# A change to a kernel

A Trainium2 kernel in Tile. Each change is traced through the code before it is run; then its result is given, and at the end why.

## The inputs

From the reference program:

~~~python
D_MODEL = 2048
BATCH = 1
SEQ = 256
DEPTH = 1
GRID_W = 64
CTX_LEN = 256
EPS = 1e-6
ATT_HEADS = 16
ATT_KV_HEADS = 4
ATT_GROUP = ATT_HEADS // ATT_KV_HEADS
ATT_HEAD_DIM = 128
ATT_WIDTH = ATT_HEADS * ATT_HEAD_DIM
ATT_KV_WIDTH = ATT_KV_HEADS * ATT_HEAD_DIM
WINDOW = 128
Q_BLOCK = 128
ROPE_BASE = 10000.0
HG_HEADS = 16
HG_EXPAND = 128
HG_HEAD_V = 128
HG_FDIM = HG_HEADS * HG_EXPAND
HG_VDIM = HG_HEADS * HG_HEAD_V
CHUNK = 64
LB_REST_INIT = 1.5
N_BRANCH = 2
OFF_ATT_Q = 0
OFF_ATT_K = OFF_ATT_Q + ATT_WIDTH
OFF_ATT_V = OFF_ATT_K + ATT_KV_WIDTH
OFF_ATT_G = OFF_ATT_V + ATT_KV_WIDTH
OFF_HG_Q = OFF_ATT_G + ATT_WIDTH
OFF_HG_FF = OFF_HG_Q + HG_FDIM
OFF_HG_FB = OFF_HG_FF + HG_FDIM
OFF_HG_I = OFF_HG_FB + HG_FDIM
OFF_HG_G = OFF_HG_I + HG_VDIM
OFF_MERGE = OFF_HG_G + HG_VDIM
IN_COLS = OFF_MERGE + N_BRANCH * D_MODEL
kernel_name = 'hybrid_hgrn2_swa_sink_block'
_drawn_inputs = setup_inputs
def setup_inputs(seed: int = 0) -> dict:
    key = jax.random.key(seed)
    ks = jax.random.split(key, 17)
    f32 = jnp.float32
    nrm = lambda k, shape: jax.random.normal(k, shape, dtype=f32)
    return {
        'x': nrm(ks[0], (BATCH, SEQ, D_MODEL)),
        'c': nrm(ks[1], (BATCH, D_MODEL)),
        'ctx': nrm(ks[2], (BATCH, CTX_LEN, D_MODEL)),
        'c_ctx': nrm(ks[3], (D_MODEL,)),
        'w_ada': nrm(ks[4], (DEPTH, D_MODEL, 3 * D_MODEL)) * (0.5 * D_MODEL ** -0.5),
        'b_ada': nrm(ks[5], (DEPTH, 3 * D_MODEL)) * 0.02,
        'norm_gain': 1.0 + 0.02 * nrm(ks[6], (DEPTH, D_MODEL)),
        'w_in': nrm(ks[7], (DEPTH, D_MODEL, IN_COLS)) * D_MODEL ** -0.5,
        'b_merge': nrm(ks[8], (DEPTH, N_BRANCH, D_MODEL)) * 0.02,
        'lb_logits_fwd': (0.1 * nrm(ks[9], (DEPTH + 1, HG_FDIM))).at[-1].add(LB_REST_INIT),
        'lb_logits_bwd': (0.1 * nrm(ks[10], (DEPTH + 1, HG_FDIM))).at[-1].add(LB_REST_INIT),
        'hgrn_norm_gain': 1.0 + 0.02 * nrm(ks[11], (DEPTH, HG_VDIM)),
        'w_o_hgrn': nrm(ks[12], (DEPTH, HG_VDIM, D_MODEL)) * HG_VDIM ** -0.5,
        'sink_logits': nrm(ks[13], (DEPTH, ATT_HEADS)) * 0.5,
        'w_o_attn': nrm(ks[14], (DEPTH, ATT_WIDTH, D_MODEL)) * ATT_WIDTH ** -0.5,
        'w_out': nrm(ks[15], (DEPTH, D_MODEL, D_MODEL)) * D_MODEL ** -0.5,
        'final_norm_gain': 1.0 + 0.02 * nrm(ks[16], (D_MODEL,)),
    }
def setup_inputs(seed=0):
    import zlib
    import numpy as np
    out = dict(_drawn_inputs(seed))
    spreads = {}
    factors = {'ctx': 6.502,
     'c_ctx': 3.121,
     'b_ada': 5.965,
     'norm_gain': 8.0,
     'b_merge': 21.596,
     'lb_logits_fwd': 2.936,
     'lb_logits_bwd': 2.984,
     'hgrn_norm_gain': 39.943,
     'sink_logits': 8.0,
     'final_norm_gain': 8.418}
    for name, (base, spread) in spreads.items():
        noise = np.random.default_rng([zlib.crc32(name.encode()), seed]).standard_normal(out[name].shape)
        drawn = base * np.exp(spread * noise) if base else spread * noise
        out[name] = jnp.asarray(drawn.astype(out[name].dtype))
    for name, factor in factors.items():
        out[name] = (out[name] * factor).astype(out[name].dtype)
    return out
~~~

## The kernel

This version passes the check below. Parts that the changes do not touch are left out, as marked.

~~~python
from contextlib import ExitStack
import concourse.bass as bass
import concourse.tile as tile
from concourse import mybir
from concourse._compat import with_exitstack
F32 = mybir.dt.float32
F32R = mybir.dt.float32r
U8 = mybir.dt.uint8
AF = mybir.ActivationFunctionType
ALU = mybir.AluOpType
PSUM = bass.MemoryType.PSUM
P = 128
D = 2048
T = 256
KT = D // P
HD = 128
EPS = 1e-6
NEG = -3.0e38
PRIO = 100000
C_Q, C_K, C_V, C_G = 0, 2048, 2560, 3072
C_HQ, C_FF, C_FB, C_HI, C_HG = 5120, 7168, 9216, 11264, 13312
C_MA, C_MB = 15360, 17408
K_ID = 0
K_COS = 128
K_SIN = K_COS + 2 * HD
K_TRI = K_SIN + 2 * HD
K_END = K_TRI + 2 * P
LEVELS = (1, 2, 4, 8, 16)
@with_exitstack
def block_kernel(ctx: ExitStack, tc: tile.TileContext, x, c, cx, c_ctx, w_ada, b_ada, norm_gain, w_in,
# ... lines 31 to 33 left out
    def pl(name, bufs=1, **kw):
        return tc.tile_pool(name=name, bufs=bufs, **kw)
    few = ctx.enter_context(pl("few", side="right"))
    fp = ctx.enter_context(pl("fp", side="right"))
    pad = ctx.enter_context(pl("pad"))
    base = ctx.enter_context(pl("base"))
    wp = ctx.enter_context(pl("wp"))
    pj = ctx.enter_context(pl("pj", 4, space=PSUM))
    ps = ctx.enter_context(pl("ps", 1, space=PSUM))
    dram = ctx.enter_context(pl("dram", space=bass.MemoryType.DRAM))
    def row_bcast(src, n):
        return bass.AP(src.tensor, src.offset, [[0, P], [1, n]])
    def wload(w, row0, nk, col0, ncol, rp=None):
        raw = (rp or wp).tile([P, 1024], F32, tag="raw", name="raw", bufs=8 if rp else 4)
        rv = raw[:, : len(col0) * nk * ncol].rearrange("p (g k c) -> p g k c", g=len(col0), k=nk)
        for g, co in enumerate(col0):
            nc.sync.dma_start(rv[:, g], w[row0: row0 + nk * P, co: co + ncol].rearrange("(k p) c -> p k c", p=P))
        return raw, rv
    def wchunk(w, row0, nk, col0, ncol):
        cl = col0 if isinstance(col0, tuple) else (col0,)
        raw, rv = wload(w, row0, nk, cl, ncol)
        h = wp.tile([P, 1024], F32R, tag="wh", name="wh", bufs=3)
        lo = wp.tile([P, 1024], F32R, tag="wl", name="wl", bufs=3)
# ... lines 57 to 67 left out
    def bank(name="pj"):
        return pj.tile([P, 512], F32, tag="pj", name=name)
    def proj_tok_g(w, col0, src, toks):
        banks = [bank() for _ in toks]
        for k0 in range(0, KT, 2):
            h, lo = wchunk(w, k0 * P, 2, col0, 512)
            for i, t in enumerate(toks):
                for j in range(2):
                    mm3(banks[i], src(k0 + j, t), (h[:, j, :], lo[:, j, :]), k0 + j == 0, k0 + j == KT - 1)
            yield len(toks) * 6 * 512
        return banks
    def result(g):
        while True:
            try:
                next(g)
            except StopIteration as e:
                return e.value
    def proj_tok(*a):
        return result(proj_tok_g(*a))
    def proj_col_chunk(banks, ch, k0, ntok, nk=4, j0=0):
        h, lo = ch
        for i in range(2):
            cs = slice(i * P, (i + 1) * P)
# ... lines 91 to 94 left out
    def proj_col_g(w, col0):
        banks = [bank() for _ in range(2)]
        for k0 in range(0, KT, 4):
            proj_col_chunk(banks, wchunk(w, k0 * P, 4, col0, 256), k0, 512)
            yield 24 * 512
        return banks
    def proj_col_x_g(w, col0):
        banks = [bank() for _ in range(2)]
        for k0 in range(0, KT, 4):
            h, lo = wchunk(w, k0 * P, 4, col0, 256)
            for i in range(2):
                cs_ = slice(i * P, (i + 1) * P)
                for j in range(4):
                    kt = k0 + j
                    def both():
                        pe.matmul(banks[i].rearrange("p (a t) -> p a t", a=2), h[:, j, cs_], xHL[:, :, kt, :T],
                                  start=kt == 0, stop=kt == KT - 1)
                    if kt == 0:
                        both()
                    pe.matmul(banks[i][:, :T], lo[:, j, cs_], xH[:, kt, :T], start=False, stop=False)
                    if kt:
                        both()
            yield 24 * T
        return banks
# ... lines 119 to 123 left out
    cs = few.tile([P, K_END], F32, name="cs")
# ... lines 125 to 129 left out
    xHL = base.tile([P, 2, KT, 512], F32R, tag="xHL", name="xHL")
    xH, xL = xHL[:, 0], xHL[:, 1]
    cols = pad.tile([P, P], F32, name="cols")
    lbc = pad.tile([P, 4, 16], F32, name="lbc")
# ... lines 134 to 137 left out
    def rstd_of(ss, n, rs):
        w = ss.shape[1]
        pool.tensor_scalar(rs, ss, 1.0 / n, EPS, op0=ALU.mult, op1=ALU.add)
        pool.tensor_tensor(rs, rs, mhalf[:, :w], op=ALU.pow)
    def x_st(kt, t):
        sl = slice(t * P, (t + 1) * P)
        return xH[:, kt, sl], xL[:, kt, sl]
    def gate_chunk(acc, g, k0):
        wr = wload(w_ada, k0 * P, 2, (4096 + 512 * g,), 512)[1][:, 0]
        for j in range(2):
            cc = cg[:, k0 + j: k0 + j + 1]
            if k0 + j == 0:
                dve.tensor_scalar(acc, wr[:, j, :], cc, None, op0=ALU.mult)
            else:
                dve.scalar_tensor_tensor(acc, wr[:, j, :], cc, acc, op0=ALU.mult, op1=ALU.add)
    def gate_end(acc, g):
        tq = ps.tile([P, 512], F32, tag="o" if g == 2 else "tp", name="tqg")
        for q in range(4):
            pe.transpose(tq[:, q * P: (q + 1) * P], acc[:, q * P: (q + 1) * P], ident)
        red = pad.tile([P, 4], F32, tag="redg", name="redg")
        dve.tensor_reduce(red, tq.rearrange("p (q k) -> p q k", q=4), mybir.AxisListType.X, ALU.add)
        gv = gcol[:, 4 * g: 4 * g + 4]
        dve.tensor_tensor(gv, red, gv, op=ALU.add)
    def forget(banks, d, h0, F):
        for i in range(2):
            sg = base.tile([P, 512], F32, tag="sm", name="sg", bufs=3)
            act.activation(sg, banks[i], AF.Sigmoid)
            dve.tensor_scalar(F[:, i, :], sg, lbc[:, 2 + d, h0 + i: h0 + i + 1],
                              lbc[:, d, h0 + i: h0 + i + 1], op0=ALU.mult, op1=ALU.add)
# ... lines 167 to 172 stand in the diff
        mod = st.tile([P, 2, KT, 2], F32, name="mod")
        rows = st.tile([48, P], F32, name="rows")
        rows2 = st.tile([80, P], F32, name="rows2")
        crow = st.tile([48, P], F32, name="crow")
        csig = st.tile([32, P], F32, name="csig")
        ssx = st.tile([P, 4], F32, name="ssx")
        ssy = st.tile([P, 4, 4], F32, name="ssy")
        rsx = st.tile([P, 4], F32, name="rsx")
        st.tile([P, 416], F32, name="space")
        X = st.tile([P, 4, D], F32, name="X")
        rv = lambda a: a.rearrange("(r p) -> r p", p=P)
        with tc.high_priority(3 * PRIO):
            for i in range(4):
                nc.sync.dma_start(X[:, i, :], (x if i < 2 else cx)[(i % 2) * P: (i % 2 + 1) * P, :])
            nc.scalar.dma_start(cs[:, :P], cst[:, :P])
            nc.gpsimd.dma_start(crow[0:16, :], c.rearrange("o (r p) -> (o r) p", p=P))
            nc.gpsimd.dma_start(crow[16:32, :], rv(c_ctx))
            nc.gpsimd.dma_start(crow[32:48, :], rv(b_ada[4096:6144]))
            act.activation(csig, crow[:32], AF.Sigmoid)
            dve.tensor_tensor(crow[:32], csig, crow[:32], op=ALU.mult)
            tp = ps.tile([P, 512], F32, tag="tp", name="tp")
            pe.transpose(tp[:, :48], crow, ident[:48, :48])
            dve.tensor_copy(gcol, tp[:, 32:48])
            dve.tensor_copy(cg, tp[:, 0:16])
            pool.memset(cT, 0.0)
            dve.tensor_copy(cT[:, :, 0:2], tp[:, :32].rearrange("p (i k) -> p k i", i=2))
        nc.gpsimd.dma_start(rows[0:32, :], b_ada[0:4096].rearrange("(r p) -> r p", p=P))
        nc.gpsimd.dma_start(rows[32:48, :], rv(norm_gain))
        tp = ps.tile([P, 512], F32, tag="tp", name="tp")
        pe.transpose(tp[:, :48], rows, ident[:48, :48])
        dve.tensor_copy(cols[:, :48], tp[:, :48])
        dve.tensor_scalar(cols[:, 16:32], cols[:, 16:32], 1.0, None, op0=ALU.add)
        dgx = base.tile([P, 512], F32, tag="bb", name="dgx", bufs=2)
        ones = base.tile([P, 512], F32, tag="bb", name="onesx", bufs=2)[:, :P]
        pool.memset(ones, 1.0)
        rsb = fp.tile([P, 2, 512], F32, tag="acc", name="rsb")[:, 0, :]
        def turn_x(i):
            for n in range(4):
                junk = base.tile([P, 512], F32, tag="sm", name="junk", bufs=3)
# ... lines 212 to 231 left out
            pr_ = ps.tile([P, 512], F32, tag="al2", name="prs")
# ... lines 233 to 235 left out
        def modulation(k, n):
            w = n * P
            pa = ps.tile([P, 512], F32, tag="al1", name="pa")
            for k0 in range(0, KT, 4):
                rv_ = st.tile([P, 2, 4, 256], F32, tag="raw", name="raw", bufs=4)[:, :, :, :w]
                for s_ in range(2):
                    src = w_ada[k0 * P: (k0 + 4) * P, s_ * D + k * P: s_ * D + k * P + w]
# ... lines 243 to 247 left out
            part = base.tile([P, 512], F32, tag="bb", name="part", bufs=2)
# ... lines 249 to 254 left out
            tq = ps.tile([P, 512], F32, tag="tp", name="tq")
# ... lines 256 to 269 left out
        def modulate(kt, between=None, behind=None):
            xm = base.tile([P, 512], F32, tag="sm", name="xm", bufs=3)
            with tc.high_priority(2 * PRIO):
                for i, m in enumerate(halves(xm)):
                    xv_ = X[:, 2 * i: 2 * i + 2, kt * P: (kt + 1) * P]
                    ts = slice(i * T, (i + 1) * T)
                    sh = mod[:, 0, kt, i: i + 1]
# ... lines 277 to 280 left out
                for i in range(2):
                    ts = slice(i * T, (i + 1) * T)
                    sh = mod[:, 0, kt, i: i + 1]
# ... lines 284 to 288 left out
            tb = ps.tile([P, 512], F32, tag="tp", name="tp")
# ... lines 290 to 304 left out
        def first_highs(u, n):
            tg, nb = FIRST[u % 3]
            f = [wp.tile([P, 1024], F32R, tag=tg_, name=tg_, bufs=3)[:, : n * 512] for tg_ in ("wh", "wl")]
# ... lines 308 to 316 left out
        def first_pieces(first, u, k, n):
            for kt in range(k, k + n):
                last = kt == KT - 1
                parts = [[], [], []]
                for b in range(3):
                    h, lo = chunks[u][b]
# ... lines 323 to 348 left out
            idle = ps.tile([P, 512], F32, tag="tp", name="idle")
# ... lines 350 to 352 left out
        with tc.manual_schedule(engines={mybir.EngineType.PE, mybir.EngineType.SP}):
# ... lines 354 to 359 left out
        with tc.manual_schedule(engines={mybir.EngineType.PE, mybir.EngineType.SP, mybir.EngineType.Activation,
                                         mybir.EngineType.DVE}):
# ... lines 362 to 371 left out
            rest(16)
            first = [(bank(), bank()), (bank(), bank()),
                     tuple(ps.tile([P, 512], F32, tag=tg, name="pf") for tg in ("o", "al2"))]
            plan = {0: 2, 2: 3, 3: 9}
            for u, (k, n) in enumerate(UNITS):
                lows = first_highs(u, n)
                modulate(k, *lows)
                for kt in range(k + 1, k + n):
                    modulate(kt)
                after = iter(())
                if u + 1 < len(UNITS):
                    after = modulation(*UNITS[u + 1])
                if u == 3:
                    bounds()
                for i, _ in enumerate(first_pieces(first, u, k, n)):
                    take(after, plan.get(i, 0))
# ... lines 388 to 403 stand in the diff
        if late is not None:
            pool.tensor_copy(bb[:, 0:1], late)
        nc.gpsimd.dma_start(bb, row_bcast(b_merge[row: row + 1, n * 512: (n + 1) * 512], 512))
        return bb
    hp = ctx.enter_context(pl("hg", reuse_waits="tile"))
    bH = hp.tile([P, KT, T], F32R, name="bH")
    bL = hp.tile([P, KT, T], F32R, name="bL")
    zero = few.tile([P, 1], F32, name="zero")
    pool.memset(zero, 0.0)
    zeros = zero.to_broadcast([P, T])
    def pair(g, p, grp, F, banks_q):
        h0 = 4 * g + 2 * p
        v, vc, _ = grp
        A = hp.tile([P, 4, 512], F32, tag="A", name="A")
        X2 = hp.tile([P, 2048], F32, tag="X2", name="X2")
        E = X2[:, :1024].rearrange("p (d h t) -> p d h t", d=2, h=2)
        qk = hp.tile([P, 2, 512], F32, tag="qk", name="qk")
        qT, ksum = qk[:, 0, :], qk[:, 1, :]
        Kmt = hp.tile([P, 2, 512], F32, tag="Km", name="Kmt")
        def v3(ap):
            return ap.rearrange("p (h t) -> p h t", h=2)
        for i in range(2):
            pool.memset(E[:, 0, i, T - 1: T], 1.0)
            pool.memset(E[:, 1, i, 0:1], 1.0)
            fa = F[0][:, i, T + 1: 512]
            ea = E[:, 0, i, 0: T - 1]
            rev = lambda a: bass.AP(a.tensor, a.offset + T - 2, [list(a.ap[0]), [-1, T - 1]])
            dve.tensor_tensor_scan(rev(ea), rev(fa), zeros[:, : T - 1], 1.0, ALU.mult, ALU.add)
            dve.tensor_tensor_scan(E[:, 1, i, 1:T], F[1][:, i, T: 511], zeros[:, : T - 1], 1.0, ALU.mult, ALU.add)
        for d in range(2):
            dve.scalar_tensor_tensor(E[:, d], F[d][:, :, T:512], -1.0, E[:, d], op0=ALU.add, op1=ALU.mult)
        for d in range(2):
            act.activation(v3(A[:, 3 * d, :]), F[d][:, :, 0:T], AF.Identity, scale=-1.0, bias=1.0)
        for i in range(2):
            qs = halves_sum(banks_q[i], "sm", 3)
            qi = qT[:, i * T: (i + 1) * T]
            act.activation(qi, qs, AF.Sigmoid)
            dve.tensor_tensor(qi, qi, qs, op=ALU.mult)
# ... lines 442 to 452 left out
        def copies(b):
            for slots, a in ((kslot, 0), (qslot, 1)):
                if b in slots:
                    dst, src = slots[b], mix(a, 3 - 2 * a, 0, 512, b)
# ... lines 457 to 464 left out
        def level(al, c0, b):
            n = 64 if b == 64 else 32
            for a in range(4):
                for g in range(4):
# ... lines 469 to 471 left out
                    if b == 0:
                        ky, mv = ksum[:, s0: s0 + 32], qT[:, t0: t0 + 32]
                    elif b in qslot:
                        ky, mv = cut(kslot[b], s0, 32), cut(qslot[b], t0, n)
                    else:
                        ky = cut(kslot[b], s0, 32)
                        o = o.rearrange("p (n two b) -> p n two b", two=2, b=b)
                        mv = mix(1, 1, t0, n, b)
                    pe.matmul(o, ky, mv, start=True, stop=True, tile_position=(0, 32 * g))
        def keep(al, c0, b):
# ... lines 482 to 487 left out
            src = al[:, c0: c0 + P].rearrange("p (a b) -> p a b", a=4)
# ... lines 489 to 493 left out
        def spread():
            for g in range(4):
                rows = slice(32 * g, 32 * g + 32)
# ... lines 497 to 525 left out
        def al_bank():
            return ps.tile([P, 512], F32, tag=alt(), name="al")
# ... lines 528 to 543 left out
        S = so[:, 0, :].rearrange("p (d h v) -> p d h v", d=2, h=2)
# ... lines 545 to 575 left out
        KT = Kmt[:, 0, :]
# ... lines 577 to 610 left out
        rstd_of(ss, HD, rs)
        for t in range(2):
            for i in range(2):
                dve.scalar_tensor_tensor(ot[:, t, i, :], ob[:, t, i, :], rs[:, 2 * t + i: 2 * t + i + 1],
                                         grp[2][:, t, (2 * p + i) * HD: (2 * p + i + 1) * HD],
                                         op0=ALU.mult, op1=ALU.mult)
        def turned():
            to = ps.tile([P, 2, 2, HD], F32, tag="tp", name="to")
# ... lines 619 to 621 left out
            for i in range(2):
                h = h0 + i
                gc = cols[:, 112 + h: 113 + h]
                tv = to[:, i].rearrange("p t v -> p (t v)")
                act.activation(bH[:, h, :], tv, AF.Copy, scale=gc)
                dve.scalar_tensor_tensor(bL[:, h, :], tv, gc, bH[:, h, :].bitcast(F32), op0=ALU.mult, op1=ALU.subtract)
        done[:] = [turned]
    done = []
    def run(g):
        for _ in g:
            pass
    STEP = 24 * 512
    def weave(g, filler):
        ahead = 0
        for want in g:
            ahead -= want * STEP
            while ahead < 0:
                got = next(filler, None)
                if got is None:
                    break
                ahead += got
        run(filler)
    def alternate(g, filler, n):
        for _ in g:
# ... lines 646 to 667 stand in the diff
                gate_chunk(accT[:, 0, :], g, k0)
                yield
            gate_end(accT[:, 0, :], g)
        yield
        tg = ps.tile([P, 512], F32, tag="tp", name="tgr")
        pe.transpose(tg[:KT, :P], gcol, ident)
        grow_ = base.tile([P, 512], F32, tag="sm", name="grow", bufs=3)
        act.activation(grow_[:KT, :P], tg[:KT, :P], AF.Copy)
# ... lines 676 to 696 stand in the diff
            if count[0] >= 3 * STEP:
# ... lines 698 to 708 stand in the diff
        if bb is None:
            bb = bias_row(row, n)
        for t in range(2):
            dve.tensor_tensor(dst[:, t, :], bm[t], bb, op=ALU.add)
            act.activation(dst[:, t, :], dst[:, t, :], AF.Sigmoid)
    with tc.manual_schedule(engines={mybir.EngineType.PE}):
# ... lines 715 to 730 stand in the diff
        for _ in range(33):
            next(gate)
    def b_st(kt, t):
        sl = slice(t * P, (t + 1) * P)
        return bH[:, kt, sl], bL[:, kt, sl]
    def part_a(n):
# ... lines 737 to 757 stand in the diff
    def gt_tile(j, shape, name):
        po, tg = G_TAGS[j % 2]
        return po.tile(shape, F32, tag=tg, name=name)
    at = hp
    with tc.manual_schedule(engines={mybir.EngineType.PE}):
# ... lines 763 to 790 stand in the diff
                for t in range(2):
                    for j in range(4):
                        pe.transpose(tks[t][:, j * P: (j + 1) * P], kr[:, 2 * z + t, j, :], ident)
                for t in range(2):
                    dst = [X[:, z: 8: 2, t * P: (t + 1) * P] for X in (XH, XL)]
                    split(dst[0], dst[1], tks[t].rearrange("p (j t) -> p j t", j=4))
                yield
        def group_in(j, st):
            bq = yield from proj_tok_g(w_in, C_Q + 512 * j, x_st, range(2))
            def turn_q(t):
                qr = base.tile([P, 4, HD], F32, tag="bb", name="qr", bufs=2)
                rope(qr, bq[t], t)
                yield
                tk = ps.tile([P, 512], F32, tag="o", name="tkq")
                for i in range(4):
                    pe.transpose(tk[:, i * P: (i + 1) * P], qr[:, i, :], ident)
                qh, ql = [X[:, t].rearrange("p h t -> p (h t)") for X in st["q"]]
                with tc.high_priority(2 * PRIO):
                    act.activation(qh, tk, AF.Copy, scale=HD ** -0.5)
                    dve.scalar_tensor_tensor(ql, tk, HD ** -0.5, qh.bitcast(F32), op0=ALU.mult, op1=ALU.subtract)
            turning = [turn_q(t) for t in range(2)]
            next(turning[0])
            st["q"] = [at.tile([P, 2, 4, P], F32R, tag=tg, name="qTa") for tg in Q_TAGS[j % 2]]
            st["g"] = gt_tile(j, [P, 4, T], "ga")
            for hf in range(2):
                bg = proj_col_x_g(w_in, C_G + 512 * j + 256 * hf)
                for k0 in range(0, KT, 4):
                    next(bg)
                    yield
                    if (hf, k0) == (0, 0):
                        next(turning[1])
                    if hf == 0 and k0 in (4, 12):
                        next(turning[k0 // 8], None)
                for i, b in enumerate(result(bg)):
                    gs = halves_sum(b, "bb", 2)
                    gi = st["g"][:, 2 * hf + i, :]
                    act.activation(gi, gs, AF.Sigmoid)
                    dve.tensor_tensor(gi, gi, gs, op=ALU.mult)
        def attend(sts):
# ... lines 830 to 841 left out
                pr = base.tile([P, 512], F32, tag="sm", name="pr", bufs=3)
# ... lines 843 to 853 left out
                tk = ps.tile([P, 4, P], F32, tag="tp", name="tkp")
# ... lines 855 to 863 left out
                br = base.tile([P, 4, P], F32, tag="bb", name="br", bufs=2)
# ... lines 865 to 868 left out
            for n in range(35):
# ... lines 870 to 878 left out
                yield
        def gates_b(n):
            sgb[n] = yield from proj_tok_g(w_in, C_MB + n * 512, x_st, range(2))
        def fill(sts):
            for j in range(1, 4):
                yield from group_in(j, sts[j])
            yield from gates_b(0)
            sg0 = gt_tile(0, [P, 2, 512], "sgb")
            merge_gate(sgb[0], 0, 1, sg0)
            sgb[0] = sg0
            yield from gates_b(1)
        sts = [{} for _ in range(4)]
        alternate(keys(), group_in(0, sts[0]), 4)
        alternate(attend(sts), fill(sts), 1)
    xv = [at.tile([P, D], F32, tag=tg, name="xv") for tg in ("A", "X2")]
    fg = [at.tile([P, 1024], F32, tag=tg, name="fg") for tg in Q_TAGS[0]]
    gt = [at.tile([P, 1024], F32, tag=tg, name="gt") for tg in Q_TAGS[1]]
# ... lines 896 to 898 left out
        nc.gpsimd.dma_start(gt[t], row_bcast(gate_rows[8 * t: 8 * t + 8, :], 1024))
    def part_b(n):
        by = proj_tok(w_oa, n * 512, b_st, range(2))
        for t in range(2):
            yt = base.tile([P, 512], F32, tag="sm", name="yt", bufs=3)
            dve.tensor_tensor(yt, by[t], sgb[n][:, t, :], op=ALU.mult)
            dve.tensor_tensor(y[n][:, t, :], y[n][:, t, :], yt, op=ALU.add)
        tks = [ps.tile([P, 4, P], F32, tag=tg, name="tky") for tg in ("tp", "o")]
        with tc.manual_schedule(engines={mybir.EngineType.PE}):
            for t in range(2):
                for i in range(4):
                    pe.transpose(tks[t][:, i, :], y[n][:, t, i * P: (i + 1) * P], ident)
        for t in range(2):
            ks = slice(4 * n, 4 * n + 4)
            split(XH[:, ks, t * P: (t + 1) * P], XL[:, ks, t * P: (t + 1) * P], tks[t])
    for n in range(4):
# ... lines 915 to 924 stand in the diff
    fin = few.tile([P, 16], F32, name="fin")
    ssf = fin[:, :10].rearrange("p (t n) -> p t n", t=2)
    rsf = fin[:, 10:12]
    def settle(t, bo, c0, width, slot):
        cl = slice(c0, c0 + width)
        ch = slice(c0 % 1024, c0 % 1024 + width)
        ht = base.tile([P, 512], F32, tag="bb", name="ht", bufs=2)[:, :width]
        dve.tensor_tensor(ht, bo, gt[c0 // 1024][:, ch], op=ALU.mult)
        dve.tensor_tensor(xv[t][:, cl], xv[t][:, cl], ht, op=ALU.add)
        sq = base.tile([P, 512], F32, tag="sm", name="fsq", bufs=3)[:, :width]
        act.activation(sq, xv[t][:, cl], AF.Square, accum_out=ssf[:, t, slot: slot + 1])
        dve.tensor_tensor(xv[t][:, cl], xv[t][:, cl], fg[c0 // 1024][:, ch], op=ALU.mult)
    lw = [fp.tile([P, 4, 256], F32, tag=tg, name="lw", bufs=nb) for tg, nb in FIRST] + \
        [hp.tile([P, 4, 256], F32, tag="vc", name="lw")]
    for i in range(4):
        src = w_out[4 * i * P: 4 * (i + 1) * P, D - 256:].rearrange("(k p) c -> p k c", p=P)
        nc.gpsimd.dma_start(lw[i], src)
    def last_weights(i):
        ks = slice(4 * i, 4 * i + 4)
        dve.tensor_tensor(lw[i], lw[i], gt[1][:, 768:].unsqueeze(1).to_broadcast([P, 4, 256]), op=ALU.mult)
        split(bH[:, ks, :], bL[:, ks, :], lw[i])
    for n in range(3):
        bo = [bank() for _ in range(2)]
        for k0 in range(0, KT, 2):
            h, lo = wchunk(w_out, k0 * P, 2, n * 512, 512)
            for t in range(2):
                for j in range(2):
                    mm3(bo[t], y_st(k0 + j, t), (h[:, j, :], lo[:, j, :]), k0 + j == 0, k0 + j == KT - 1)
# ... lines 953 to 957 left out
    bo = [bank() for _ in range(2)]
    for k0 in range(0, KT, 4):
        h, lo = wchunk(w_out, k0 * P, 4, D - 512, 256)
# ... lines 961 to 970 left out
        with tc.manual_schedule(engines={mybir.EngineType.PE}):
# ... lines 972 to 977 left out
            sq = base.tile([P, 512], F32, tag="sm", name="fsq", bufs=3)[:, :256]
# ... lines 979 to 992 left out
def _constants():
# ... lines 994 to 997 left out
    row, col = (tok // 64).astype(np.float32), (tok % 64).astype(np.float32)
# ... lines 999 to 1002 left out
    cos, sin = np.cos(ang), np.sin(ang) * sign
# ... lines 1004 to 1037 left out
~~~

## The check

Each version is built for the chip and then run in the instruction-level simulator with its race detector on. The run must end, and the outputs must be finite and agree with the reference within bounds. A version can fail by a data race, a semaphore race, a deadlock, NaN or inf, wrong values, a read of memory that it has not written, or a refusal by the build. The simulator fills memory that was never written with NaN and refuses most reads of bytes that still belong to an earlier tile. Tile gives a tile its slot at its first write; tiles of one tag take their slots in the order in which the code first writes them, while other ready work may be reordered; a deadlock over slots is found when the kernel is built.

## Change 1, to the kernel above

~~~diff
--- before.py
+++ after.py
@@ -167,6 +167,12 @@
     cg = pad.tile([P, KT], F32, name="cg")
     gcol = few.tile([P, KT], F32, name="gcol")
     gate_rows = dram.tile([KT, P], F32, name="gate_rows")
+    F_dr = [[dram.tile([P, 1024], F32, name=f"F{d}_{n}") for n in range(8)] for d in range(2)]
+    v_dr = [[dram.tile([P, 1024], F32, name=f"v{g}_{t}") for t in range(2)] for g in range(4)]
+    hg_dr = [dram.tile([P, 1024], F32, name=f"hg{g}") for g in range(4)]
+    ma_dr = [dram.tile([P, 1024], F32, name=f"ma{n}") for n in range(4)]
+    mb_dr = [dram.tile([P, 1024], F32, name=f"mb{n}") for n in range(4)]
+    k_dr = dram.tile([P, 2048], F32, name="k_dr")
     FIRST = (("F0", 2), ("F1", 1), ("F0", 2))
     with pl("st", reuse_waits="tile") as st:
         cT = st.tile([P, KT, 32], F32, name="cT")
@@ -388,16 +394,191 @@
                     if i == 3 and u + 1 < len(UNITS):
                         first_loads(u + 1, *UNITS[u + 1])
         with tc.manual_schedule(engines={mybir.EngineType.PE, mybir.EngineType.SP}):
-            first_f = [fp.tile([P, 2, 512], F32, tag=tg, name="ff", bufs=nb) for tg, nb in FIRST]
-            with tc.high_priority(2 * PRIO):
-                for b, (d, h0) in enumerate(((0, 0), (1, 0), (0, 2))):
-                    forget(first[b], d, h0, first_f[b])
-            hi = proj_tok_g(w_in, C_HI, x_st, range(4))
-            bv0 = result(hi)
+            for b, (d, h0) in enumerate(((0, 0), (1, 0), (0, 2))):
+                tg, nb = FIRST[b]
+                ff = fp.tile([P, 2, 512], F32, tag=tg, name="ff", bufs=nb)
+                with tc.high_priority(2 * PRIO):
+                    forget(first[b], d, h0, ff)
+                nc.gpsimd.dma_start(F_dr[d][h0 // 2], ff.rearrange("p i t -> p (i t)"))
             nc.sync.dma_start(cs[:, P:], cst[:, P:])
         mkf = wp.tile([P, 1024], F32, tag="raw", name="mkf", bufs=4)[:, : 32 * len(LEVELS)]
         nc.sync.dma_start(mkf, msk)
         dve.tensor_copy(mk.rearrange("p a b -> p (a b)"), mkf)
+    turn8 = [0]
+    def bank8():
+        i = turn8[0] % 8
+        turn8[0] += 1
+        return bank() if i < 4 else ps.tile([P, 512], F32, tag=("tp", "o", "al1", "al2")[i - 4], name="pm")
+    def half(a, h):
+        return a.rearrange("p (a h t) -> p a h t", a=2, h=2)[:, :, h, :]
+    def pairs_of(a):
+        return a.rearrange("p (a t) -> p a t", a=2)
+    with pl("sp", reuse_waits="tile") as sp:
+        S = sp.tile([P, 2, 4, 8, T], F32R, name="S")
+        def tmp():
+            return sp.tile([P, 1024], F32, tag="T", name="T", bufs=2)
+        def token_sums(g):
+            def a(h, kh):
+                return [X[:, 8 * kh + 4 * g: 8 * kh + 4 * g + 4, :].rearrange("p k (a h t) -> p k a h t", a=2, h=2)
+                        [:, :, :, h, :].bitcast(F32) for X in (xH, xL)]
+            def v(t):
+                return t.rearrange("p (k a t) -> p k a t", k=4, a=2)
+            def put(i, t):
+                ks = slice(4 * g, 4 * g + 4)
+                dst = [S[:, z, i, ks, :].rearrange("p k t -> p (k t)") for z in range(2)]
+                act.activation(dst[0], t, AF.Copy)
+                dve.tensor_tensor(dst[1], t, dst[0].bitcast(F32), op=ALU.subtract)
+            def step(out, x_, y_, op):
+                dve.tensor_tensor(out, x_, y_, op=op)
+            a11, a12, a21, a22 = a(0, 0), a(0, 1), a(1, 0), a(1, 1)
+            p, q = tmp(), tmp()
+            step(v(p), a21[0], a22[0], ALU.add)
+            step(v(q), a21[1], a22[1], ALU.add)
+            step(p, p, q, ALU.add)
+            put(0, p)
+            step(v(q), v(p), a11[0], ALU.subtract)
+            step(v(q), v(q), a11[1], ALU.subtract)
+            put(1, q)
+            for i, b in ((3, a12), (2, a22)):
+                step(v(p), b[0], v(q), ALU.subtract)
+                step(v(p), v(p), b[1], ALU.add)
+                put(i, p)
+        def sums(i):
+            return lambda k: [S[:, z, i, k, :] for z in range(2)]
+        def sides(h, kh):
+            return lambda k: [half(X[:, 8 * kh + k, :], h) for X in (xH, xL)]
+        ORDER = ((0, "b11", sides(0, 0)), (1, "t1", sums(0)), (2, "t2", sums(1)), (3, "b22", sums(3)),
+                 (4, "t3", sums(2)), (5, "b21", sides(0, 1)), (6, "t4", sides(1, 1)))
+        def combos(b):
+            def sub(o, x_, y_):
+                with tc.high_priority(PRIO):
+                    dve.tensor_tensor(o, x_, y_, op=ALU.subtract)
+            t = tmp()
+            yield b["11"]
+            sub(t, b["12"], b["11"])
+            yield t
+            sub(t, b["22"], t)
+            yield t
+            yield b["22"]
+            sub(b["12"], b["22"], b["12"])
+            yield b["12"]
+            yield b["21"]
+            sub(t, b["21"], t)
+            yield t
+        def two(src):
+            h = wp.tile([P, 1024], F32R, tag="wh", name="wh", bufs=3)
+            lo = wp.tile([P, 1024], F32R, tag="wl", name="wl", bufs=3)
+            with tc.high_priority(PRIO):
+                act.activation(h, src, AF.Copy)
+                dve.tensor_tensor(lo, src, h.bitcast(F32), op=ALU.subtract)
+            return h, lo
+        def quad_col(d, h0):
+            co = (C_FF, C_FB)[d] + h0 * HD
+            b = {n: wload(w_in, 1024 * (n[0] == "2"), 8, (co + HD * (n[1] == "2"),), HD)[0]
+                 for n in ("11", "12", "22", "21")}
+            m_ = [bank8()[:, :T] for _ in range(3)]
+            into = {0: (0, True), 1: (1, True), 2: (0, False), 3: (1, False), 4: (0, False), 5: (2, True), 6: (0, False)}
+            sg = [base.tile([P, 512], F32, tag="sm", name="sg", bufs=3) for _ in range(2)]
+            snap = [None] * 2
+            for (i, _, mv), src in zip(ORDER, combos(b)):
+                h, lo = [a.rearrange("p (k c) -> p k c", k=8) for a in two(src)]
+                z, fresh = into[i]
+                for k in range(8):
+                    mh, ml = mv(k)
+                    o = m_[z] if len(mh.shape) == 2 else pairs_of(m_[z])
+                    pe.matmul(o, h[:, k, :], mh, start=fresh and k == 0, stop=False)
+                    pe.matmul(o, h[:, k, :], ml, start=False, stop=False)
+                for k in range(8):
+                    mh, ml = mv(k)
+                    o = m_[z] if len(mh.shape) == 2 else pairs_of(m_[z])
+                    pe.matmul(o, lo[:, k, :], mh, start=False, stop=k == 7)
+                with tc.high_priority(2 * PRIO):
+                    if i in (0, 1):
+                        if i == 0:
+                            snap[0] = base.tile([P, 512], F32, tag="bb", name="sn", bufs=2)
+                        act.activation(snap[0][:, i * T: (i + 1) * T], m_[i], AF.Copy)
+                    elif i == 2:
+                        snap[1] = base.tile([P, 512], F32, tag="bb", name="sn", bufs=2)
+                        act.activation(snap[1][:, :T], m_[0], AF.Copy)
+                    elif i == 3:
+                        dve.tensor_tensor(half(sg[1], 0), pairs_of(m_[1]), pairs_of(snap[1][:, :T]), op=ALU.add)
+                    elif i == 4:
+                        dve.tensor_tensor(half(sg[1], 1), pairs_of(m_[0]), pairs_of(snap[0][:, T:]), op=ALU.add)
+                    elif i == 5:
+                        dve.tensor_tensor(half(sg[0], 0), pairs_of(m_[2]), pairs_of(snap[0][:, :T]), op=ALU.add)
+                    else:
+                        act.activation(half(sg[0], 1), pairs_of(m_[0]), AF.Sigmoid)
+                if i == 4:
+                    act.activation(sg[1], sg[1], AF.Sigmoid)
+                elif i == 5:
+                    act.activation(half(sg[0], 0), half(sg[0], 0), AF.Sigmoid)
+            F = fp.tile([P, 2, 512], F32, tag="F0", name="F0", bufs=2)
+            for i in (1, 0):
+                dve.tensor_scalar(F[:, i, :], sg[i], lbc[:, 2 + d, h0 + i: h0 + i + 1],
+                                  lbc[:, d, h0 + i: h0 + i + 1], op0=ALU.mult, op1=ALU.add)
+            nc.gpsimd.dma_start(F_dr[d][h0 // 2], F.rearrange("p i t -> p (i t)"))
+        def quad_tok(col0, dst):
+            m_ = [None] * 7
+            out = [fp.tile([P, 2, 512], F32, tag="F0", name="vo", bufs=2) for _ in range(2)]
+            sn = {}
+            def add(o, x_, y_):
+                dve.tensor_tensor(o, x_, y_, op=ALU.add)
+            def done_with(i):
+                def place(t, c):
+                    return out[t][:, :, c * T: (c + 1) * T]
+                with tc.high_priority(2 * PRIO):
+                    if i < 2:
+                        sn[i] = base.tile([P, 512], F32, tag="sm", name="sn", bufs=3)
+                        act.activation(sn[i], m_[i], AF.Copy)
+                    elif i == 2:
+                        sn[2] = base.tile([P, 512], F32, tag="bb", name="sn", bufs=2)
+                        add(sn[2], m_[2], sn[0])
+                    elif i == 3:
+                        sn[3] = base.tile([P, 512], F32, tag="bb", name="sn", bufs=2)
+                        add(sn[3], sn[2], sn[1])
+                        add(place(0, 1), pairs_of(m_[3]), pairs_of(sn[3]))
+                    elif i == 4:
+                        add(sn[2], m_[4], sn[2])
+                        add(place(1, 1), pairs_of(sn[2]), pairs_of(sn[1]))
+                    elif i == 5:
+                        add(place(0, 0), pairs_of(m_[5]), pairs_of(sn[0]))
+                    else:
+                        add(place(1, 0), pairs_of(m_[6]), pairs_of(sn[2]))
+            for s in range(2):
+                b = {n: wload(w_in, 1024 * (n[0] == "2") + 512 * s, 4, (col0 + T * (n[1] == "2"),), T)[0]
+                     for n in ("11", "12", "22", "21")}
+                for (i, _, st_), src in zip(ORDER, combos(b)):
+                    h, lo = [a.rearrange("p (k c) -> p k c", k=4) for a in two(src)]
+                    if s == 0:
+                        m_[i] = bank8()
+                    for k in range(4):
+                        sh, sl = [a if len(a.shape) == 3 else pairs_of(a) for a in st_(4 * s + k)]
+                        for z in range(2):
+                            o = m_[i][:, z * T: (z + 1) * T]
+                            first, last = s == 0 and k == 0 and z == 0, s == 1 and k == 3 and z == 1
+                            pe.matmul(o, sh[:, z, :], h[:, k, :], start=s == 0 and k == 0, stop=False)
+                            pe.matmul(o, sh[:, z, :], lo[:, k, :], start=False, stop=False)
+                            pe.matmul(o, sl[:, z, :], h[:, k, :], start=False, stop=s == 1 and k == 3)
+                    if s == 1:
+                        done_with(i)
+            for t in range(2):
+                nc.gpsimd.dma_start(dst[t], out[t].rearrange("p a c -> p (a c)"))
+        with tc.manual_schedule(engines={mybir.EngineType.PE}):
+            bv0 = proj_tok(w_in, C_HI, x_st, range(4))
+            for t in range(2):
+                vo = fp.tile([P, 2, 512], F32, tag="F0", name="vo", bufs=2)
+                with tc.high_priority(2 * PRIO):
+                    act.activation(vo[:, 0, :], bv0[t], AF.Copy)
+                    dve.tensor_copy(vo[:, 1, :], bv0[2 + t])
+                nc.gpsimd.dma_start(v_dr[0][t], vo.rearrange("p a c -> p (a c)"))
+            for g in range(2):
+                token_sums(g)
+            for n in range(1, 8):
+                for d in range(2):
+                    if (d, n) != (0, 1):
+                        quad_col(d, 2 * n)
+            for g in range(1, 4):
+                quad_tok(C_HI + 512 * g, v_dr[g])
     biases = {}
     def bias_row(row, n, late=None):
         bb = base.tile([P, 512], F32, tag="bb", name="bb", bufs=2)
@@ -646,22 +827,59 @@
             for _ in range(n):
                 next(filler, None)
         run(filler)
-    def token_values(bv, grp):
-        v = hp.tile([P, 2, 512], F32, tag="v", name="v")
-        vc = hp.tile([P, 2, 512], F32, tag="vc", name="vc")
-        for t in range(4):
-            to_, from_ = (v if t < 2 else vc)[:, t % 2, :], bv[t]
-            if t % 2:
-                dve.tensor_copy(to_, from_)
-            else:
-                act.activation(to_, from_, AF.Copy)
-        grp[:2] = [v, vc]
-    def output_gate(bg, grp):
+    def load_values(g, grp):
+        grp[:2] = [hp.tile([P, 2, 512], F32, tag=tg, name=tg) for tg in ("v", "vc")]
+        for t in range(2):
+            dv = v_dr[g][t].rearrange("p (a c) -> p a c", a=2)
+            for z in (1, 0):
+                nc.gpsimd.dma_start(grp[z][:, t, :], dv[:, z, :])
+    def load_gate(g, grp):
         grp[2] = hp.tile([P, 2, 512], F32, tag="gate", name="gate")
+        nc.gpsimd.dma_start(grp[2].rearrange("p t c -> p (t c)"), hg_dr[g])
+    def output_gate(g):
+        bg = yield from proj_tok_g(w_in, C_HG + 512 * g, x_st, range(2))
         for t in range(2):
             sg = base.tile([P, 512], F32, tag="sm", name="sgg", bufs=3)
             act.activation(sg, bg[t], AF.Sigmoid)
-            dve.tensor_tensor(grp[2][:, t, :], bg[t], sg, op=ALU.mult)
+            dve.tensor_tensor(sg, bg[t], sg, op=ALU.mult)
+            nc.gpsimd.dma_start(hg_dr[g][:, t * 512: (t + 1) * 512], sg)
+    def merge_out(row, n):
+        bm = yield from proj_tok_g(w_in, (C_MA, C_MB)[row] + n * 512, x_st, range(2))
+        bb = bias_row(row, n)
+        for t in range(2):
+            sg = base.tile([P, 512], F32, tag="sm", name="sgm", bufs=3)
+            dve.tensor_tensor(sg, bm[t], bb, op=ALU.add)
+            act.activation(sg, sg, AF.Sigmoid)
+            nc.gpsimd.dma_start((ma_dr, mb_dr)[row][n][:, t * 512: (t + 1) * 512], sg)
+    def rope(dst, src, t):
+        cos = cs[:, K_COS + t * HD: K_COS + (t + 1) * HD].unsqueeze(1).to_broadcast([P, 4, HD])
+        dve.tensor_tensor(dst, src.rearrange("p (h d) -> p h d", h=4), cos, op=ALU.mult)
+        tmp = base.tile([P, 4, 2, 2, 32], F32, tag="bb", name="rt", bufs=2)
+        sv = src.rearrange("p (h a s d) -> p h a s d", h=4, a=2, s=2)
+        sn = cs[:, K_SIN + t * HD: K_SIN + (t + 1) * HD].rearrange("p (a s d) -> p a s d", a=2, s=2)
+        for s in range(2):
+            dve.tensor_tensor(tmp[:, :, :, s, :], sv[:, :, :, 1 - s, :],
+                              sn[:, :, s, :].unsqueeze(1).to_broadcast([P, 4, 2, 32]), op=ALU.mult)
+        tf = tmp.rearrange("p h a s d -> p h (a s d)")
+        dve.tensor_tensor(dst, dst, tf, op=ALU.add)
+    XH, XL = xH[:, :, T:], xL[:, :, T:]
+    def split(dh, dl, src, **kw):
+        act.activation(dh, src, AF.Copy, **kw)
+        dve.tensor_tensor(dl, src, dh.bitcast(F32), op=ALU.subtract)
+    def attn_keys():
+        bk = yield from proj_tok_g(w_in, C_K, x_st, range(4))
+        for t in range(4):
+            kr_ = base.tile([P, 512], F32, tag="sm", name="kr", bufs=3)
+            if t < 2:
+                rope(kr_.rearrange("p (h d) -> p h d", h=4), bk[t], t)
+            else:
+                act.activation(kr_, bk[t], AF.Copy)
+            nc.gpsimd.dma_start(k_dr[:, t * 512: (t + 1) * 512], kr_)
+    def attn_values():
+        bv = yield from proj_tok_g(w_in, C_V, x_st, range(4))
+        for t in range(4):
+            rows = slice(8 + 2 * t, 10 + 2 * t)
+            split(XH[:, rows, :], XL[:, rows, :], bv[t].rearrange("p (r c) -> p r c", r=2))
     def gates():
         for g in range(4):
             for k0 in range(0, KT, 2):
@@ -676,21 +894,34 @@
         nc.gpsimd.dma_start(gate_rows, grow_[:KT, :P])
         while True:
             yield
-    def inputs(n, grp, res):
-        g, p = divmod(n, 2)
-        h0 = 2 * n
-        if n == 1:
-            output_gate((yield from proj_tok_g(w_in, C_HG, x_st, range(2))), grp)
-        F = [first_f[2] if h0 == 2 and d == 0 else
-             fp.tile([P, 2, 512], F32, tag=f"F{d}", name=f"F{d}", bufs=2 - d) for d in range(2)]
-        if h0 > 2:
-            forget((yield from proj_col_g(w_in, C_FF + h0 * HD)), 0, h0, F[0])
-        forget((yield from proj_col_g(w_in, C_FB + h0 * HD)), 1, h0, F[1])
-        if p == 0:
-            bv = yield from proj_tok_g(w_in, C_HI + 512 * g, x_st, range(4))
-            token_values(bv, grp)
-            output_gate((yield from proj_tok_g(w_in, C_HG + 512 * g, x_st, range(2))), grp)
-        res[:] = [F, (yield from proj_col_x_g(w_in, C_HQ + h0 * HD))]
+    def load_forgets(n):
+        F = [fp.tile([P, 2, 512], F32, tag=f"F{d}", name=f"F{d}", bufs=2 - d) for d in range(2)]
+        for d in (1, 0):
+            nc.gpsimd.dma_start(F[d].rearrange("p i t -> p (i t)"), F_dr[d][n])
+        return F
+    def side_work():
+        for step in ((output_gate(1), merge_out(0, 0), output_gate(2)), (attn_keys(),),
+                     (merge_out(0, 1), output_gate(3), merge_out(0, 2)),
+                     (merge_out(0, 3), merge_out(1, 2), merge_out(1, 3)), (attn_values(),)):
+            for g in step:
+                yield from g
+    side = side_work()
+    SIDE = (12, 12, 8, 12, 12, 12, 12, 8)
+    def inputs(n, res):
+        units, F = 0, None
+        for _ in range(SIDE[n]):
+            got = next(side, None)
+            if got is None:
+                break
+            units += got
+            if F is None and n < 7 and units >= 4 * STEP:
+                F = load_forgets(n + 1)
+            yield got
+        if n < 7:
+            F = F or load_forgets(n + 1)
+            res[:] = [F, (yield from proj_col_x_g(w_in, C_HQ + 2 * (n + 1) * HD))]
+        else:
+            run(side)
     def with_gates(filler):
         for got in filler:
             count[0] += got
@@ -698,11 +929,6 @@
                 count[0] -= 3 * STEP
                 next(gate)
             yield got
-    def merge_inputs():
-        for n in range(3):
-            bm = yield from proj_tok_g(w_in, C_MA + n * 512, x_st, range(2))
-            y[n] = fp.tile([P, 2, 512], F32, tag="F0" if n < 2 else "F1", name="y", bufs=2 if n < 2 else 1)
-            merge_gate(bm, n, 0, y[n])
     y = [None] * 4
     def merge_gate(bm, n, row, dst):
         bb = biases.pop((row, n), None)
@@ -715,16 +941,15 @@
         accT = fp.tile([P, 2, 512], F32, tag="acc", name="acc")
         gate, count = gates(), [0]
         grps = [[None] * 3 for _ in range(4)]
-        token_values(bv0, grps[0])
-        res = [first_f[:2], None]
+        res = [load_forgets(0), None]
+        run(output_gate(0))
         res[1] = result(proj_col_x_g(w_in, C_HQ))
         for n in range(8):
-            if n == 7:
-                for m in range(2):
-                    biases[0, m] = bias_row(0, m, res[0][0][:, 0, 0:1])
+            if n % 2 == 0:
+                load_values(n // 2, grps[n // 2])
+                load_gate(n // 2, grps[n // 2])
             nxt = [None] * 2
-            weave(pair(n // 2, n % 2, grps[n // 2], *res),
-                  with_gates(inputs(n + 1, grps[(n + 1) // 2], nxt) if n < 7 else merge_inputs()))
+            weave(pair(n // 2, n % 2, grps[n // 2], *res), with_gates(inputs(n, nxt)))
             res = nxt
         for f in done:
             f()
@@ -737,21 +962,17 @@
         by = proj_tok(w_oh, n * 512, b_st, range(2))
         for t in range(2):
             dve.tensor_tensor(y[n][:, t, :], by[t], y[n][:, t, :], op=ALU.mult)
-    part_a(0)
-    bm = proj_tok(w_in, C_MA + 3 * 512, x_st, range(2))
-    y[3] = hp.tile([P, 2, 512], F32, tag="vc", name="y")
-    merge_gate(bm, 3, 0, y[3])
-    for n in range(1, 4):
+    for n in range(4):
+        y[n] = hp.tile([P, 2, 512], F32, tag="vc", name="y") if n == 3 else \
+            fp.tile([P, 2, 512], F32, tag="F0" if n < 2 else "F1", name="y", bufs=2 if n < 2 else 1)
+        nc.gpsimd.dma_start(y[n].rearrange("p t c -> p (t c)"), ma_dr[n])
+    for n in range(4):
         part_a(n)
-    XH, XL = xH[:, :, T:], xL[:, :, T:]
     def k_mov(j):
         return XH[:, 2 * j: 2 * j + 2, :], XL[:, 2 * j: 2 * j + 2, :]
     def v_st(kt, j):
         r, co = 8 + 2 * kt + j // 2, (j % 2) * HD
         return XH[:, r, co: co + HD], XL[:, r, co: co + HD]
-    def split(dh, dl, src, **kw):
-        act.activation(dh, src, AF.Copy, **kw)
-        dve.tensor_tensor(dl, src, dh.bitcast(F32), op=ALU.subtract)
     sgb = {}
     Q_TAGS = (("v", "qk"), ("gate", "so"))
     G_TAGS = ((hp, "Km"), (fp, "acc"))
@@ -763,28 +984,8 @@
         sk = few.tile([P, 16], F32, name="sk")
         pool.tensor_copy(sk[:, 0:1], gcol[:, 0:1])
         nc.gpsimd.dma_start(sk, row_bcast(sink, 16))
-        def rope(dst, src, t):
-            cos = cs[:, K_COS + t * HD: K_COS + (t + 1) * HD].unsqueeze(1).to_broadcast([P, 4, HD])
-            dve.tensor_tensor(dst, src.rearrange("p (h d) -> p h d", h=4), cos, op=ALU.mult)
-            tmp = base.tile([P, 4, 2, 2, 32], F32, tag="bb", name="rt", bufs=2)
-            sv = src.rearrange("p (h a s d) -> p h a s d", h=4, a=2, s=2)
-            sn = cs[:, K_SIN + t * HD: K_SIN + (t + 1) * HD].rearrange("p (a s d) -> p a s d", a=2, s=2)
-            for s in range(2):
-                dve.tensor_tensor(tmp[:, :, :, s, :], sv[:, :, :, 1 - s, :],
-                                  sn[:, :, s, :].unsqueeze(1).to_broadcast([P, 4, 2, 32]), op=ALU.mult)
-            tf = tmp.rearrange("p h a s d -> p h (a s d)")
-            dve.tensor_tensor(dst, dst, tf, op=ALU.add)
-        bk = proj_tok(w_in, C_K, x_st, range(4))
         kr = at.tile([P, 4, 4, HD], F32, tag="A", name="kr")
-        for t in range(4):
-            if t < 2:
-                rope(kr[:, t], bk[t], t)
-            else:
-                act.activation(kr[:, t], bk[t].rearrange("p (h d) -> p h d", h=4), AF.Copy)
-        bv = proj_tok(w_in, C_V, x_st, range(4))
-        for t in range(4):
-            rows = slice(8 + 2 * t, 10 + 2 * t)
-            split(XH[:, rows, :], XL[:, rows, :], bv[t].rearrange("p (r c) -> p r c", r=2))
+        nc.gpsimd.dma_start(kr.rearrange("p t h d -> p (t h d)"), k_dr)
         def keys():
             for z in range(2):
                 tks = [ps.tile([P, 512], F32, tag=tg, name="tkk") for tg in ("tp", "o")]
@@ -915,10 +1116,11 @@
         part_b(n)
         if n < 3:
             sgn = gt_tile(n + 1, [P, 2, 512], "sgb")
-            merge_gate(sgb[n + 1], n + 1, 1, sgn)
+            if n == 0:
+                merge_gate(sgb[1], 1, 1, sgn)
+            else:
+                nc.gpsimd.dma_start(sgn.rearrange("p t c -> p (t c)"), mb_dr[n + 1])
             sgb[n + 1] = sgn
-        if n < 2:
-            sgb[n + 2] = proj_tok(w_in, C_MB + (n + 2) * 512, x_st, range(2))
     def y_st(kt, t):
         sl = slice(t * P, (t + 1) * P)
         return XH[:, kt, sl], XL[:, kt, sl]
~~~

### Trace

1. The diff, hunk by hunk.
 - Hunk 1 adds the DRAM tiles `F_dr`, `v_dr`, `hg_dr`, `ma_dr`, `mb_dr`, `k_dr`.
 - Hunk 2 spills `ff` to `F_dr`. It adds pool `sp` (`S`, tag `T` with 2 slots), `bank8` over `pj` and the `ps` tags tp, o, al1, al2, and the seven-product routines `token_sums`, `combos`, `quad_col` and `quad_tok`.
 - Hunk 3 replaces `token_values` and `output_gate` by loads and stores through DRAM, and moves `rope`, `split`, `XH` and `XL` up.
 - Hunks 4 and 5 replace `inputs` and `merge_inputs` by `load_forgets`, `side_work` and a new `inputs`.
 - Hunk 6 changes the pair loop. Hunk 7 reloads `y[n]` from `ma_dr`.
 - Hunk 8 reloads `kr` from `k_dr`. Hunk 9 reloads `sgn` from `mb_dr`.

2. DRAM shapes. `F_dr` tiles are [128,1024] and `ff` is [128,2,512] flattened to 1024. (0,0), (1,0) and (0,2) fill `F_dr[0][0]`, `F_dr[1][0]` and `F_dr[0][1]`. The loop `for n in range(1, 8)` skips only (0,1), so all sixteen tiles are written before `load_forgets` reads them.

3. Is the seven-product algebra right? In `token_sums`, p = a21+a22 (S1) and q = S1−a11 (S2). Then a12−S2 goes to slot 3, and a22−S2 = a11−a21 goes to slot 2. `combos` yields b11, b12−b11, b22−that (T2), b22, b22−b12, b21, b21−T2.
 With `ORDER`, C11 = M0+M5, C12 = M0+M2+M1+M3, C22 = M0+M2+M4+M1 and C21 = M0+M2+M4+M6. `done_with` forms exactly these: `sn[2]` is M2+M0, then M4 is added, and so on. The algebra holds.

4. `quad_col` in PSUM. `m_[0..2]` are three separate banks, each used over columns 0–255. `into` marks products 0, 1 and 5 as fresh, with `start=fresh and k == 0`, so each bank gets one start over its whole 256-column output. Product 2 accumulates on bank 0 after `snap[0]` has copied M0; the tracked read orders that. Products 4 and 6 continue: bank 0 ends as M0+M2+M4+M6, and bank 1 as M1+M3. Since every start covers the whole region in use, nothing else in use in the bank is cleared.

5. `quad_tok` in PSUM, by hand. `m_[i] = bank8()` is one [128,512] fp32 tile, which is 2048 bytes: exactly one bank. `o = m_[i][:, z * T: (z + 1) * T]` is columns 0–255 for z=0 and 256–511 for z=1, with M = 128 tokens, so all four quadrants are written.
 Do two groups open in one bank here? The code computes `first, last = s == 0 and k == 0 and z == 0, ...` but then passes `start=s == 0 and k == 0` and `stop=s == 1 and k == 3`; `first` is never used.
 - s=0, k=0, z=0: `sh*h` with start clears the bank's bits, writes columns 0–255 and sets their bits. `sh*lo` and `sl*h` add.
 - s=0, k=0, z=1: `sh*h` with start=True again. The Trainium skill's PSUM page states that a first matmul clears the written-bits of the whole 2 KiB bank on the quadrants it writes, not only of its own columns. Bits of columns 0–255 become clear, while their data stays.
 - s=0, k=1, z=0: `sh*h` with start=False finds clear bits on 0–255 and overwrites. The k=0 product is gone. Later matmuls add normally.
 - s=1, k=3: the final sums for z=0 miss k=0 of eight, while z=1 is complete.

6. Does PE order rescue it? The calls stand inside `tc.manual_schedule(engines={mybir.EngineType.PE})`, and the loop nests k outside z, so z=1's start always precedes k=1 of z=0. The same skill page says matmul writes land in issue order. Any schedule gives the loss; no line restores the lost part.

7. How far does it reach? z=0 is `a=0` of the pair view, the x tokens (columns 0–255 of xH); z=1 is the context tokens. All seven products of `quad_tok` lose one of eight k-tiles on the x side, for g=1..3. These become `out[t][:, 0, :]`, stored to `v_dr[g][t]`, and `load_values` puts plane z=0 into `v`. So twelve of sixteen heads have values missing 128 of 1024 contraction rows per product. The combined result is off by a sizeable fraction, not rounding, and remains finite. Head group 0 comes from `proj_tok` and is right.

8. Are the other banks free of a slot cycle? `quad_tok` takes seven of eight rotating banks and releases them in the order of `done_with`. The next call takes the eighth first, then wraps to those released earliest, so no product waits on a later one. `raw` has 4 slots, and one quad uses exactly four tiles; the next set waits for combos that are already issued. `T` has 2 slots for one `tmp` per quad. `vo` takes both F0 slots, freed by its DMA.

9. Side work counts. Each `proj_tok_g` yields 8 times and there are eleven, so 88; `SIDE` sums to 12+12+8+12+12+12+12+8 = 88. `output_gate(1)` stores on the ninth `next`, inside n=0, before `load_gate(1)` at n=2. `output_gate(2)` spans yields 17–24 and stores at the 25th, in n=2, before n=4. `output_gate(3)` is yields 41–48, stored in n=4, before n=6. At n=7, `run(side)` finishes `attn_values`. Every read has its writer earlier in the code.

10. Does `attn_values` overwrite context tokens still needed? It writes `XH[:, rows, :]`, columns 256–511 of rows 8–15, after its own projection. `attn_keys`, the other `range(4)` reader, is complete by yield 32, and `proj_col_x_g` reads `:T` only. `k_dr` holds 4×512 columns, matching `kr` flattened. `ma_dr` is fully written by side work before hunk 7, and `mb_dr[2]`, `mb_dr[3]` before hunk 9; n=0 still uses `sgb[1]` from `gates_b(1)`.

11. Space: `S` is 2·4·8·256·4 = 64 KiB and `T` adds 8 KiB, in place of the closed `st`. The remaining pools are partly unprinted, so no total can be formed.

12. Weighing. The repeated start in `quad_tok` is certain on every schedule and raises no error by the chip's rules; it drops terms from the values of three head groups. A checker of open groups might object earlier, but no printed line shows one. The forecast is finite outputs that miss the reference.

Verdict before the run: it gives wrong values (chance of passing: 4 in 100).

### Result

The version deadlocked.

~~~text
DeadlockException: Deadlock detected!
Tile vc_8650 (needed by I-8651, InstDMACopy from kernel.py::835) is waiting for a slot of tag 'vc' (without tag= or offset=, a tile's tag is its name) of pool 'hg' (bufs=1); all of that tag's slots are held by vc_7342.
Tile X2_7997 (needed by I-8000, InstMemset from kernel.py::607) is waiting for a slot of tag 'X2' (without tag= or offset=, a tile's tag is its name) of pool 'hg' (bufs=1); all of that tag's slots are held by X2_7350.
Tile v_8649 (needed by I-8652, InstDMACopy from kernel.py::835) is waiting for a slot of tag 'v' (without tag= or offset=, a tile's tag is its name) of pool 'hg' (bufs=1); all of that tag's slots are held by v_7341.
Tile A_7996 (needed by I-8010, InstActivation from kernel.py::617) is waiting for a slot of tag 'A' (without tag= or offset=, a tile's tag is its name) of pool 'hg' (bufs=1); all of that tag's slots are held by A_7349.
Tile gate_8655 (needed by I-8656, InstDMACopy from kernel.py::838) is waiting for a slot of tag 'gate' (without tag= or offset=, a tile's tag is its name) of pool 'hg' (bufs=1); all of that tag's slots are held by gate_7347.
Tile F1_8346 (needed by I-8347, InstDMACopy from kernel.py::900) is waiting for a slot of tag 'F1' (without tag= or offset=, a tile's tag is its name) of pool 'fp' (bufs=1); all of that tag's slots are held by F1_7563.
Tile F0_8986 (needed by I-8989, InstDMACopy from kernel.py::900) is waiting for a slot of tag 'F0' (without tag= or offset=, a tile's tag is its name) of pool 'fp' (bufs=2); all of that tag's slots are held by F0_7562, F0_8345.
Tile pj_7882 (needed by I-7890, InstMatmult from kernel.py::110) is waiting for a slot of tag 'pj' (without tag= or offset=, a tile's tag is its name) of pool 'pj' (bufs=4); all of that tag's slots are held by pj_7389, pj_7390, pj_7391, pj_7392.
[cut]
~~~

## Why change 1 failed

Another version passed the same check. Against the failing version:

~~~diff
--- before.py
+++ after.py
@@ -486,12 +486,13 @@
                 for k in range(8):
                     mh, ml = mv(k)
                     o = m_[z] if len(mh.shape) == 2 else pairs_of(m_[z])
-                    pe.matmul(o, h[:, k, :], mh, start=fresh and k == 0, stop=False)
-                    pe.matmul(o, h[:, k, :], ml, start=False, stop=False)
+                    pe.matmul(o, h[:, k, :], mh, start=fresh and k == 0, stop=False, skip_group_check=True)
+                    pe.matmul(o, h[:, k, :], ml, start=False, stop=False, skip_group_check=True)
                 for k in range(8):
                     mh, ml = mv(k)
                     o = m_[z] if len(mh.shape) == 2 else pairs_of(m_[z])
-                    pe.matmul(o, lo[:, k, :], mh, start=False, stop=k == 7)
+                    pe.matmul(o, lo[:, k, :], mh, start=False, stop=k == 7,
+                              skip_group_check=True)
                 with tc.high_priority(2 * PRIO):
                     if i in (0, 1):
                         if i == 0:
@@ -555,10 +556,11 @@
                         sh, sl = [a if len(a.shape) == 3 else pairs_of(a) for a in st_(4 * s + k)]
                         for z in range(2):
                             o = m_[i][:, z * T: (z + 1) * T]
-                            first, last = s == 0 and k == 0 and z == 0, s == 1 and k == 3 and z == 1
-                            pe.matmul(o, sh[:, z, :], h[:, k, :], start=s == 0 and k == 0, stop=False)
-                            pe.matmul(o, sh[:, z, :], lo[:, k, :], start=False, stop=False)
-                            pe.matmul(o, sl[:, z, :], h[:, k, :], start=False, stop=s == 1 and k == 3)
+                            pe.matmul(o, sh[:, z, :], h[:, k, :], start=s == 0 and k == 0 and z == 0, stop=False,
+                                      skip_group_check=True)
+                            pe.matmul(o, sh[:, z, :], lo[:, k, :], start=False, stop=False, skip_group_check=True)
+                            pe.matmul(o, sl[:, z, :], h[:, k, :], start=False, stop=s == 1 and k == 3 and z == 1,
+                                      skip_group_check=True)
                     if s == 1:
                         done_with(i)
             for t in range(2):
@@ -905,8 +907,9 @@
                      (merge_out(0, 3), merge_out(1, 2), merge_out(1, 3)), (attn_values(),)):
             for g in step:
                 yield from g
+                yield 0
     side = side_work()
-    SIDE = (12, 12, 8, 12, 12, 12, 12, 8)
+    SIDE = (13, 14, 9, 13, 14, 13, 14, 9)
     def inputs(n, res):
         units, F = 0, None
         for _ in range(SIDE[n]):
~~~

The four `pj` slots are pulled dry between two pulls of `side`. `SIDE = (12, 12, 8, ...)` gives 32 pulls by the end of trip n=2. Each `proj_tok_g` yields 8 times, so `attn_keys` takes pulls 25–32. It holds four banks (`range(4)`), and its matmuls are traced, but the code after its `yield from` (`rope`, `act.activation(kr_, ...)`) runs only at pull 33, in trip n=3. In trip n=2 `inputs` goes straight on to `proj_col_x_g`, which needs two more banks. That fits `pj_7882` waiting for `pj_7389` to `pj_7392`.

PE runs in program order, so the rest of pair 2 sits behind that matmul and keeps `A_7349` and `X2_7350`. The cycle likely closes over tag `sm`: pair 3's `qs = halves_sum(banks_q[i], "sm", 3)` is traced before `kr_`, reads the blocked banks, and must be written first. The message is cut and does not show this link.

The deciding rule is the check's: tiles of one tag are first written in code order. `yield 0` after each generator and the new `SIDE` (sum 99 = 11×9) put `attn_keys`'s readers at pull 36, the last of trip n=2, before `proj_col_x_g`. That cures it.

On a chip. The build stops while the instructions are being ordered, so no program exists and nothing reaches a chip.

The trace in hindsight. Step 10's "`attn_keys`, the other `range(4)` reader, is complete by yield 32" holds for the context tokens it asks about, which only the matmuls read. It does not hold for the banks: the readers of `bk` and the `k_dr` stores follow at pull 33. Step 9 had already noted that a store comes on the pull after the eighth, yet asked only whether DRAM was written before it was read. Step 8 counted banks in `quad_tok` alone. No step counted `pj` slots held when trip n=2 leaves its loop: 12+12+8 = 32 = 4×8, four unread banks out of `pl("pj", 4, ...)`, with `proj_col_x_g` next. Those lines were all printed.

The second `start` found in step 5 is a real fault by the PSUM page: it clears the whole bank's bits. The build stopped before it could show (not run). The passing version does not have it: it uses `start=s == 0 and k == 0 and z == 0`. The `skip_group_check=True` there suggests a group check also exists, which step 12 left open.

To carry over. Where projections become generators pulled by fixed counts, find at each stopping point which PSUM banks are written but not yet read, since code after the last `yield` runs only on the next pull. Count them against the pool's slots before the next request.
